# A change to a kernel

A Trainium2 kernel in Tile. Each change is traced through the code before it is run; then its result is given, and at the end why.

## The reference

~~~python
import jax, jax.numpy as jnp
from jax import lax
import numpy as np
D_MODEL = 1024
BATCH = 1
SEQ = 1024
DEPTH = 1
GRID_W = 64
D_MIX = D_MODEL
D_CONV = D_MIX // 2
D_ATTN = D_MIX - D_CONV
HEAD_DIM = 64
N_HEADS = D_ATTN // HEAD_DIM
CONV_WIDTH = 31
NA_ROWS = 8
NA_COLS = 16
D_FF = -(-8 * D_MODEL // (3 * 256)) * 256
D_IN = 2 * D_CONV + 3 * D_ATTN
EPS = 1e-6
kernel_name = "hybrid_conformer_conv_neighbourhood_attn_block"
def rms_norm(x, g):
    xf = x.astype(jnp.float32)
    y = xf * lax.rsqrt(jnp.mean(xf * xf, axis=-1, keepdims=True) + EPS)
    return (y * g.astype(jnp.float32)).astype(x.dtype)
def layer_norm(x, g, b):
    xf = x.astype(jnp.float32)
    mu = jnp.mean(xf, axis=-1, keepdims=True)
    xc = xf - mu
    y = xc * lax.rsqrt(jnp.mean(xc * xc, axis=-1, keepdims=True) + EPS)
    return (y * g.astype(jnp.float32) + b.astype(jnp.float32)).astype(x.dtype)
def conformer_conv(a, gate, dw_kernel, dw_bias, ln_g, ln_b):
    u = a * jax.nn.sigmoid(gate)
    pad = CONV_WIDTH // 2
    y = lax.conv_general_dilated(
        u, dw_kernel[:, None, :], window_strides=(1,), padding=[(pad, pad)],
        dimension_numbers=("NWC", "WIO", "NWC"), feature_group_count=u.shape[-1])
    y = y + dw_bias
    y = layer_norm(y, ln_g, ln_b)
    return jax.nn.silu(y)
def neighbourhood_attention(q, k, v, rpb):
    B, S, H, Dh = q.shape
    rows = S // GRID_W
    kh = min(NA_ROWS, rows)
    kw = NA_COLS
    qg = q.reshape(B, rows, GRID_W, H, Dh)
    kg = k.reshape(B, rows, GRID_W, H, Dh)
    vg = v.reshape(B, rows, GRID_W, H, Dh)
    cols = jnp.arange(GRID_W)
    col_start = jnp.clip(cols - kw // 2, 0, GRID_W - kw)
    col_idx = col_start[:, None] + jnp.arange(kw)[None, :]
    col_bias_idx = col_idx - cols[:, None] + (NA_COLS - 1)
    scale = Dh ** -0.5
    def row_block(r):
        row_start = jnp.clip(r - kh // 2, 0, rows - kh)
        q_r = lax.dynamic_index_in_dim(qg, r, axis=1, keepdims=False)
        k_rows = lax.dynamic_slice_in_dim(kg, row_start, kh, axis=1)
        v_rows = lax.dynamic_slice_in_dim(vg, row_start, kh, axis=1)
        k_win = k_rows[:, :, col_idx]
        v_win = v_rows[:, :, col_idx]
        s = jnp.einsum("bqhd,brqchd->bhqrc", q_r, k_win,
                       preferred_element_type=jnp.float32) * scale
        row_bias_idx = row_start + jnp.arange(kh) - r + (NA_ROWS - 1)
        bias = rpb[:, row_bias_idx][:, :, col_bias_idx]
        s = s + jnp.transpose(bias, (0, 2, 1, 3))[None].astype(jnp.float32)
        p = jax.nn.softmax(s, axis=(-2, -1))
        return jnp.einsum("bhqrc,brqchd->bqhd", p.astype(v_win.dtype), v_win)
    out = lax.map(row_block, jnp.arange(rows))
    return jnp.moveaxis(out, 0, 1).reshape(B, S, H * Dh)
def setup_inputs(seed: int = 0) -> dict:
    key = jax.random.key(seed)
    ks = jax.random.split(key, 16)
    f32 = jnp.float32
    n = lambda k, shape, s: (jax.random.normal(k, shape, f32) * s).astype(f32)
    return {
        "x": n(ks[0], (BATCH, SEQ, D_MODEL), 1.0),
        "norm1_g": 1.0 + n(ks[1], (DEPTH, D_MODEL), 0.02),
        "w_in": n(ks[2], (DEPTH, D_MODEL, D_IN), D_MODEL ** -0.5),
        "q_norm_g": 1.0 + n(ks[3], (DEPTH, HEAD_DIM), 0.02),
        "k_norm_g": 1.0 + n(ks[4], (DEPTH, HEAD_DIM), 0.02),
        "rpb": n(ks[5], (DEPTH, N_HEADS, 2 * NA_ROWS - 1, 2 * NA_COLS - 1), 0.1),
        "dw_kernel": n(ks[6], (DEPTH, CONV_WIDTH, D_CONV), CONV_WIDTH ** -0.5),
        "dw_bias": n(ks[7], (DEPTH, D_CONV), 0.02),
        "conv_ln_g": 1.0 + n(ks[8], (DEPTH, D_CONV), 0.02),
        "conv_ln_b": n(ks[9], (DEPTH, D_CONV), 0.02),
        "w_out": n(ks[10], (DEPTH, D_MIX, D_MODEL), D_MIX ** -0.5),
        "norm2_g": 1.0 + n(ks[11], (DEPTH, D_MODEL), 0.02),
        "w_gate": n(ks[12], (DEPTH, D_MODEL, D_FF), D_MODEL ** -0.5),
        "w_up": n(ks[13], (DEPTH, D_MODEL, D_FF), D_MODEL ** -0.5),
        "w_down": n(ks[14], (DEPTH, D_FF, D_MODEL), D_FF ** -0.5),
    }
def reference(x, norm1_g, w_in, q_norm_g, k_norm_g, rpb, dw_kernel, dw_bias,
              conv_ln_g, conv_ln_b, w_out, norm2_g, w_gate, w_up, w_down):
    B, S, _ = x.shape
    splits = [D_CONV, 2 * D_CONV, 2 * D_CONV + D_ATTN, 2 * D_CONV + 2 * D_ATTN]
    for l in range(DEPTH):
        h = rms_norm(x, norm1_g[l])
        z = h @ w_in[l]
        a, gate, q, k, v = jnp.split(z, splits, axis=-1)
        conv_out = conformer_conv(a, gate, dw_kernel[l], dw_bias[l],
                                  conv_ln_g[l], conv_ln_b[l])
        q = rms_norm(q.reshape(B, S, N_HEADS, HEAD_DIM), q_norm_g[l])
        k = rms_norm(k.reshape(B, S, N_HEADS, HEAD_DIM), k_norm_g[l])
        v = v.reshape(B, S, N_HEADS, HEAD_DIM)
        attn_out = neighbourhood_attention(q, k, v, rpb[l])
        mix = jnp.concatenate([conv_out, attn_out], axis=-1)
        x = x + mix @ w_out[l]
        h = rms_norm(x, norm2_g[l])
        x = x + (jax.nn.silu(h @ w_gate[l]) * (h @ w_up[l])) @ w_down[l]
    return x
_drawn_inputs = setup_inputs
def setup_inputs(seed=0):
    import zlib
    import numpy as np
    out = dict(_drawn_inputs(seed))
    spreads = {}
    factors = {'norm1_g': 5.151,
     'q_norm_g': 8.0,
     'k_norm_g': 8.0,
     'rpb': 5.783,
     'dw_bias': 11.391,
     'conv_ln_g': 19.796,
     'conv_ln_b': 19.197,
     'norm2_g': 4.093}
    for name, (base, spread) in spreads.items():
        noise = np.random.default_rng([zlib.crc32(name.encode()), seed]).standard_normal(out[name].shape)
        drawn = base * np.exp(spread * noise) if base else spread * noise
        out[name] = __import__('jax').numpy.asarray(drawn.astype(out[name].dtype))
    for name, factor in factors.items():
        out[name] = (out[name] * factor).astype(out[name].dtype)
    return out
~~~

## The kernel

This version passes the check below. Parts that the changes do not touch are left out, as marked.

~~~python
import numpy as np
import concourse.bass as bass
import concourse.tile as tile
from concourse import bacc, bass_utils, mybir
F32 = mybir.dt.float32
F32R = mybir.dt.float32r
I32 = mybir.dt.int32
AF = mybir.ActivationFunctionType
OP = mybir.AluOpType
PSUM = bass.MemoryType.PSUM
P = 128
D = 1024
S = 1024
KB = D // P
DC = 512
NH = 8
HD = 64
CW = 31
FF = 2816
FB = FF // P
EPS = 1e-6
NEG = -1e30
GW = 64
AR = 12
SIDE = ((16, 17, 18, 19, 20, 21, 22),) * 2 + ((16, 17, 18, 19, 20, 21, 22, 23, 24),) + (tuple(range(16, 28)),)
WIN = ((0, 24, 8), (8, 32, 0), (24, 32, 0), (40, 24, 0))
def layout(v):
# ... lines 28 to 35 left out
    pairs = [(k, d) for k in range(2) for d in range(2)]
    w4, g4 = [np.stack(w) for w in ([wq[k, d] for k, d in pairs], [gs[:, d, :, k] for k, d in pairs])]
    wd = f["w_down"].reshape(FB, P, D)
    par = np.concatenate([
# ... lines 40 to 47 left out
    out = {
# ... lines 49 to 52 left out
        "w4": w4.reshape(4, P, 2048),
        "g4": g4.reshape(4, P, 2048),
        "gu": gu.reshape(FB, 2, P, KB * P),
        "wd": wd,
# ... lines 57 to 61 left out
def body(tc, a):
    from contextlib import ExitStack
    with ExitStack() as ctx:
        build(ctx, tc, a)
def build(ctx, tc, a):
    nc = tc.nc
    pe, act, dve, pool = nc.tensor, nc.scalar, nc.vector, nc.gpsimd
    sb = ctx.enter_context(tc.tile_pool(name="sb", bufs=1))
    ps = ctx.enter_context(tc.tile_pool(name="ps", bufs=1, space=PSUM))
    ctx.enter_context(tc.manual_schedule())
    dr = ctx.enter_context(tc.tile_pool(name="dr", bufs=1, space=bass.MemoryType.DRAM))
    def T(tag, shape, bufs, name, dt=F32):
        return sb.tile(shape, dt, tag=tag, bufs=bufs, name=name)
    def G(name, dt=F32):
        return T("G", [P, 1024], 22, name, dt)
    def R(name):
        return T("R", [P, 1024], 3, name)
    def H(name, dt=F32):
        return T("H", [P, 4096], 6, name, dt)
    def ST(name, dt=F32):
        return T("st", [P, 512], 5, name, dt)
    def SM(name, n=8):
        return T("sm", [P, 8], 16, name)[:, :n]
    def lr(w):
        return w[:, :512], w[:, 512:]
    def mm(name):
        return ps.tile([P, 512], F32, tag="mm", bufs=4, name=name)
    def tp(name):
        return ps.tile([P, 512], F32, tag="tp", bufs=2, name=name)
    def cv(name):
        return ps.tile([P, 1024], F32, tag="cv", bufs=1, name=name)
    def split(hi, lo, src, sub=(pool,)):
        act.copy(hi, src)
        n = src.shape[-1] // len(sub)
        for i, eng in enumerate(sub):
            sl = slice(i * n, (i + 1) * n)
            eng.tensor_tensor(*[w[..., sl] for w in (lo, src, hi.bitcast(F32))], OP.subtract)
    def mac(acc, l, r, start, stop):
        (lh, ll), (rh, rl) = l, r
        pe.matmul(acc, lh, rh, start=start, stop=False, skip_group_check=True)
        pe.matmul(acc, lh, rl, start=False, stop=False, skip_group_check=True)
        pe.matmul(acc, ll, rh, start=False, stop=stop, skip_group_check=True)
    woven = []
    def weave():
        if woven:
            woven.pop(0)()
    def unravel():
        while woven:
            weave()
    chunks, raws = [], {}
    pos = [0, 0]
    def want(src, name, dst, sub=(pool,)):
        chunks.append((src, name, dst, sub))
    def issue():
        if pos[0] < len(chunks):
            src, name, _, _ = chunks[pos[0]]
            raws[pos[0]] = R(name + "r")
            d = raws[pos[0]]
            if len(src.shape) == 3:
                d = d.rearrange("p (k m) -> p k m", k=src.shape[1])
            nc.sync.dma_start(d, src)
            pos[0] += 1
    def take(n=1, ahead=True):
        for _ in range(n):
            i = pos[1]
            while pos[0] <= i:
                issue()
            _, _, dst, sub = chunks[i]
            hi, lo = dst()
            split(hi, lo, raws.pop(i), sub)
            pos[1] += 1
            if ahead and pos[0] < i + 4:
                issue()
    def take_parts(jobs, n=4, sub=pool, more=True):
        i = pos[1]
        hi, lo = chunks[i][2]()
        w = 1024 // n
        def part(o):
            sl = slice(o, o + w)
            split(hi[:, sl], lo[:, sl], raws[i][:, sl], (sub,))
            if o + w == 1024:
                raws.pop(i)
                if more:
                    issue()
        pos[1] += 1
        jobs.extend(lambda o=o: part(o) for o in range(0, 1024, w))
    def g_pair(name, into):
        def dst():
            hl = (G(name + "h", F32R), G(name + "l", F32R))
            into.append(hl)
            return hl
        return dst
# ... lines 154 to 163 left out
    BLK = {"B11": 0, "B12": 1, "B21": 2, "B22": 3}
    pw = {(w, n): dr.tile([P, 2048], F32, name=f"{w}{n}") for w in ("w4", "g4") for n in ("P1", "P2", "P3", "P4")}
    wq = {}
    def block(w, n):
        return a[w][BLK[n]] if n in BLK else pw[w, n]
    def sum_steps(w, parts):
        h = P // parts
        def put_(n, m, i):
            return lambda: nc.sync.dma_start(pw[w, n][i * h:i * h + h], block(w, m)[i * h:i * h + h])
        def add(n, m, i):
            return lambda: pool.dma_start(pw[w, n][i * h:i * h + h], block(w, m)[i * h:i * h + h], accum_op=OP.add,
                                          max_dma_last_dim=2048)
        both = range(parts)
        head = [put_(n, "B12", i) for n in ("P1", "P3") for i in both]
        head += [add(n, m, i) for n, m in (("P1", "B11"), ("P3", "B22")) for i in both]
        tail = [f(n, m, i) for n, l, r in (("P2", "P1", "B22"), ("P4", "P2", "B21"))
                for f, m in ((put_, l), (add, r)) for i in both]
        head.insert(7, tail.pop(0)) if parts == 2 else None
        return head + tail
    def wq_dst(n, j):
        def dst():
            if j == 0:
                wq[n] = H(f"w{n}", F32R)
            return [wq[n][:, o + j * 1024:o + j * 1024 + 1024] for o in (0, 2048)]
        return dst
# ... lines 189 to 193 left out
    FIRST, SECOND, ALL = slice(0, 256), slice(256, 512), slice(0, 512)
    def load_x(t):
        x_t[t] = G(f"x{t}")
        nc.sync.dma_start(x_t[t], a["x"][t * P:(t + 1) * P, :])
    def load_xt(h, kp, sl):
        if (h, kp) not in xr:
            xr[h, kp] = G(f"xt{h}{kp}").rearrange("p (k s) -> p k s", s=512)
        nc.sync.dma_start(xr[h, kp][:, :, sl], a["xt"][h, kp][:, :, sl])
# ... lines 202 to 222 left out
    t1 = [dr.tile([NH, 16, 15, ncol], F32, name=f"t1{ty}") for ty, ncol in enumerate((24, 32, 24))]
    tf = {(rh, ty): dr.tile([8, 16, NH, AR * t1[ty].shape[-1]], F32, name=f"tf{rh}{ty}")
          for rh in range(2) for ty in range(3)}
    def rstd_of(ss, scale, name):
        n = ss.shape[-1]
        sd = SM(name + "d", n)
        act.activation(sd, ss, AF.Sqrt, bias=eps, scale=scale)
        r = SM(name + "r", n)
        dve.reciprocal(r, sd)
        return r
    r1 = T("r1", [P, 8], 1, "r1")
    def h_split(h, k, sl):
        src = xr[h, k // 2][:, k % 2, sl]
        hi, lo = [w[:, k, sl] for w in hT[h]]
        act.activation(hi, src, AF.Copy, scale=g1[:, k:k + 1])
        dve.scalar_tensor_tensor(lo, src, g1[:, k:k + 1], hi.bitcast(F32), OP.mult, OP.subtract)
    def bn_sum(t, ss=None):
        st, mv = T("bn", [P, 2, 6], 2, f"sb{t}"), SM(f"sv{t}", 2)
        ss = SM(f"s1{t}", 1) if ss is None else ss
        for i in range(2):
            dve.bn_stats(st[:, i], x_t[t][:, i * 512:(i + 1) * 512])
        dve.bn_aggr(mv, st)
        dve.scalar_tensor_tensor(ss, mv[:, 0:1], mv[:, 0:1], mv[:, 1:2], OP.mult, OP.add)
        return ss, 1.0
    def sq_sum(t):
        ss = SM(f"s1{t}", 1)
        act.activation(cv(f"j{t}"), x_t[t], AF.Square, accum_out=ss)
        return ss, 1.0 / D
    def stats1(t):
        ss, scale = (bn_sum if t % 2 else sq_sum)(t)
        sd = SM(f"sd1{t}", 1)
        act.activation(sd, ss, AF.Sqrt, bias=eps, scale=scale)
        dve.reciprocal(r1[:, t:t + 1], sd)
    rb = []
    def r_rows(h):
        if not rb:
            rb.append(G("rb"))
        pt = tp(f"rb{h}")
        for i in range(4):
            pe.transpose(pt[:, i * P:(i + 1) * P], r1[:, 4 * h + i:4 * h + i + 1].to_broadcast([P, P]), ident)
        dve.tensor_copy(rb[0][:, h * 512:(h + 1) * 512], pt)
    def nat(n, t):
        z = mm(f"z{n}{t}")
        h, o = divmod(t * P, 512)
        for k in range(KB):
            mac(z, [q[:, k, o:o + P] for q in hT[h]],
                [q[:, (k % 2) * 512:(k % 2) * 512 + 512] for q in wn[n][k // 2]], k == 0, k == KB - 1)
            weave()
        return z
    u = []
    def span(t):
        lo, hi = max(0, 15 - t), min(S, S + 15 - t)
        return slice(lo, hi), slice(lo + t - 15, hi + t - 15)
    def conv_taps():
        for c in range(4):
            while len(u) <= c or not u[c][1]:
                yield False
            uc = u[c][0]
            acc = cv(f"cv{c}")
            dve.tensor_scalar(acc, uc, dwk[:, c, 15:16], dwb[:, c:c + 1], op0=OP.mult, op1=OP.add)
            yield True
            for t in range(CW):
                if t != 15 and t not in SIDE[c]:
                    o, i = span(t)
                    dve.scalar_tensor_tensor(acc[:, o], uc[:, i], dwk[:, c, t:t + 1], acc[:, o], OP.mult, OP.add)
                    yield True
            for _ in range(2 * len(SIDE[c])):
                if len(aside) <= c or not aside[c][1]:
                    side()
            dve.tensor_tensor(uc, acc, aside[c][0], OP.add)
            yield True
    aside = []
    def side_taps():
        for c in range(4):
            while len(u) <= c or not u[c][1]:
                yield
            uc = u[c][0]
            pa = G(f"pa{c}")
            aside.append([pa, False])
            for n, t in enumerate(SIDE[c]):
                o, i = span(t)
                if n == 0:
                    pool.memset(pa[:, S - 1:], 0.0)
                    act.activation(pa[:, o], uc[:, i], AF.Copy, scale=dwk[:, c, t:t + 1])
                else:
                    pr = G(f"pr{c}{t}")
                    act.activation(pr[:, o], uc[:, i], AF.Copy, scale=dwk[:, c, t:t + 1])
                    pool.tensor_tensor(pa[:, o], pa[:, o], pr[:, o], OP.add)
                aside[c][1] = n == len(SIDE[c]) - 1
                yield
    sides = side_taps()
    def side():
        next(sides, None)
    conv = conv_taps()
    def pump(n):
        for _ in range(n):
            if not next(conv, False):
                return
    qT, kT = H("qT").rearrange("p (c s) -> p c s", s=S), H("kT").rearrange("p (c s) -> p c s", s=S)
    def head_sq(n, t, z):
        sq, ss = ST(f"sq{n}{t}"), SM(f"s{n}{t}")
        r = r1[:, t:t + 1]
        if n == 0 or t < 4:
            act.activation(sq, z, AF.Square, scale=r)
            if n == 0:
                pump(1)
            dve.tensor_reduce(ss, sq.rearrange("p (h d) -> p h d", d=HD), mybir.AxisListType.X, OP.add)
        else:
            for h in range(NH):
                act.activation(sq[:, h * HD:(h + 1) * HD], z[:, h * HD:(h + 1) * HD], AF.Square, scale=r,
                               accum_out=ss[:, h:h + 1])
        sd = SM(f"d{n}{t}")
        act.activation(sd, ss, AF.Sqrt, bias=eps, scale=1.0 / HD)
        return sd
    def head_scale(n, t, z, sd):
        r = SM(f"r{n}{t}")
        dve.reciprocal(r, sd)
        dve.tensor_scalar(r, r, r1[:, t:t + 1], None, op0=OP.mult)
        zn = ST(f"zn{n}{t}")
        dve.tensor_tensor(zn.rearrange("p (h d) -> p h d", d=HD), z.rearrange("p (h d) -> p h d", d=HD),
                          r[:, :, None].to_broadcast([P, NH, HD]), OP.mult)
        return zn
    def head_T(n, t, zn):
        pt = tp(f"zt{n}{t}")
        for c in range(4):
            pe.transpose(pt[:, c * P:(c + 1) * P], zn[:, c * P:(c + 1) * P], ident)
        if n == 0:
            q5 = qT.rearrange("p c (h b i j) -> p c h b i j", h=2, b=4, j=16)
            p5 = pt.rearrange("p (c i b j) -> p c i b j", c=4, i=2, j=16)
            for i in range(2):
                act.activation(q5[:, :, t // 4, :, 2 * (t % 4) + i, :], p5[:, :, i], AF.Copy, scale=qgs)
        else:
            act.activation(kT[:, :, t * P:(t + 1) * P], pt.rearrange("p (c s) -> p c s", s=P), AF.Copy, scale=kg)
    vd = dr.tile([S, 512], F32, name="vd")
    def value_out(t, z):
        vs = ST(f"vs{t}")
        act.activation(vs, z, AF.Copy, scale=r1[:, t:t + 1])
        nc.scalar.dma_start(vd[t * P:(t + 1) * P, :], vs)
    pend = []
    def step(post=None, n_taps=4):
        todo = pend[:]
        pend.clear()
        if post is not None:
            pend.append(post)
        behind()
        for f in todo:
            f(n_taps)
        if not todo:
            pump(n_taps)
        side()
    def head_post(n, t, z):
        def f(n_taps):
            sd = head_sq(n, t, z)
            pump(1 if n == 0 else 2)
            zn = head_scale(n, t, z, sd)
            pump(1)
            woven.extend([lambda: None] * 7)
            woven.append(lambda: head_T(n, t, zn))
            if n == 0:
                side()
        return f
    def glu_step(c, h, part, accs, extra=None):
        acc = accs[part] = mm(f"gl{c}{h}{part}")
        w = [q.rearrange("p (k m) -> p k m", m=P) for q in wag[1 - part, c][0]]
        for k in range(KB):
            mac(acc, [q[:, k, :] for q in w], [q[:, k, :] for q in hT[h]], k == 0, k == KB - 1)
            weave()
        if extra:
            extra(0)
        def gate(n_taps):
            sg = accs["sg"] = ST(f"sg{c}{h}")
            row = rb[0][:, h * 512:(h + 1) * 512]
            dve.tensor_tensor(sg, acc, row, OP.mult)
            act.activation(sg, sg, AF.Sigmoid)
            dve.tensor_tensor(sg, sg, row, OP.mult)
            pump(n_taps - 1)
        def val(n_taps):
            if h == 0:
                u.append([G(f"u{c}"), False])
            dve.tensor_tensor(u[c][0][:, h * 512:(h + 1) * 512], acc, accs["sg"], OP.mult)
            u[c][1] = h == 1
            pump(3)
        step((gate, val)[part])
    aside_dma = []
    def bias_tables():
        neg = G("neg")
        pool.memset(neg, NEG)
        def fill1(ty):
            n = 15 * t1[ty].shape[-1]
            nc.sync.dma_start(t1[ty].rearrange("h j u b -> (h j) (u b)"), neg[:, :n])
        def fill2(rh, ty):
            n = 3 * AR * t1[ty].shape[-1] if ty != 1 else 2 * AR * 32
            for o in range(0, NH * AR * t1[ty].shape[-1], n):
                w = min(n, NH * AR * t1[ty].shape[-1] - o)
                nc.sync.dma_start(tf[rh, ty].rearrange("i j h c -> (i j) (h c)")[:, o:o + w], neg[:, :w])
        def run(ty, j):
            b0, shift = ((max(j - 8, 0), 15), (j, 7), (min(j, 8), 7))[ty]
            o = b0 - j + shift
            nc.sync.dma_start(t1[ty][:, j, :, b0:b0 + 16], a["rpb"][:, :, o:o + 16])
        def rows_of(rh, ty, i):
            ncol = t1[ty].shape[-1]
            a0 = max(i - 4, 0) if rh == 0 else min(i, 4)
            u0 = a0 - i + (7 if rh == 0 else 3)
            nc.sync.dma_start(tf[rh, ty][i, :, :, a0 * ncol:(a0 + 8) * ncol],
                              t1[ty][:, :, u0:u0 + 8, :].rearrange("h j u b -> j h (u b)"))
        for ty in (0, 2, 1):
            fill1(ty)
        for ty in (0, 2, 1):
            aside_dma.extend(lambda ty=ty, j=j: run(ty, j) for j in range(16))
            for rh in range(2):
                aside_dma.append(lambda rh=rh, ty=ty: fill2(rh, ty))
        for ty in (0, 2, 1):
            for rh in range(2):
                aside_dma.extend(lambda rh=rh, ty=ty, i=i: rows_of(rh, ty, i) for i in range(8))
    def behind(n=6):
        for _ in range(n):
            if aside_dma:
                aside_dma.pop(0)()
    def project(n, t, post):
        z = nat(n, t)
        step(post(n, t, z))
    zs = [mm(f"z1{t}") for t in range(2)]
    for kp in range(4):
        parts = []
        take_parts(parts, 2, dve)
        for j in range(2):
            h_split(0, 2 * kp + j, FIRST)
            parts[j]()
        if kp == 0:
            for q in range(4):
                load_xt(0, q, SECOND)
            load_x(0)
            load_x(1)
        if kp == 2:
            load_x(2)
            load_x(3)
        for j in range(2):
            for t in range(2):
                k = 2 * kp + j
                mac(zs[t], [q[:, k, t * P:(t + 1) * P] for q in hT[0]],
                    [q[:, j * 512:(j + 1) * 512] for q in wn[1][kp]], k == 0, k == KB - 1)
    for k in range(KB):
        h_split(0, k, SECOND)
    stats1(0)
    stats1(1)
    pend.extend(head_post(1, t, zs[t]) for t in range(2))
    project(1, 2, head_post)
    stats1(2)
    stats1(3)
    take(1, False)
    for q in range(4):
        load_xt(1, q, ALL)
    project(1, 3, head_post)
    for t in range(4, 8):
        load_x(t)
    take(1)
    r_rows(0)
    for k in range(4):
        h_split(1, k, ALL)
    accs = {}
    glu_step(0, 0, 0, accs)
    for k in range(4, KB):
        h_split(1, k, ALL)
    ss = SM("s14", 4)
    for t in range(4, 8):
        bn_sum(t, ss[:, t - 4:t - 3])
    act.activation(ss, ss, AF.Sqrt, bias=eps)
    dve.reciprocal(r1[:, 4:], ss)
    glu_step(0, 0, 1, accs)
    accs = {}
    glu_step(0, 1, 0, accs)
    glu_step(0, 1, 1, accs, lambda _: r_rows(1))
    for t in range(4, 8):
        project(1, t, head_post)
        if t in (4, 6):
            take()
        if t == 4:
            bias_tables()
    for c in range(1, 4):
        for h in range(2):
            accs = {}
            for part in range(2):
                glu_step(c, h, part, accs)
                if c < 3 and part == 0 or c == 3 and (h, part) != (1, 1):
                    take(2 if c == 3 and h == part == 0 else 1)
    steps = sum_steps("w4", 2)
    late_steps = sum_steps("g4", 1)
    def aside_sum():
        if steps:
            steps.pop(0)()
    def gate_sum(n=1):
        for _ in range(n):
            late_steps.pop(0)()
    for t in range(8):
        project(0, t, head_post)
        if t % 2:
            aside_sum()
        if t % 2 == 0:
            take()
    def table(rh, ty):
        n = AR * t1[ty].shape[-1]
        src = tf[rh, ty].rearrange("i j h c -> (i j) (h c)")
        if rh == 0 and ty == 0:
            parts = [(G(f"tab{k}")[:, :n * min(3, NH - 3 * k)], 3 * k) for k in range(3)]
        else:
            parts = [(H(f"tab{rh}{ty}")[:, :NH * n], 0)]
        heads = []
        for w, h0 in parts:
            nc.sync.dma_start(w, src[:, h0 * n:h0 * n + w.shape[-1]])
            heads += [w[:, o:o + n] for o in range(0, w.shape[-1], n)]
        return heads
    vwt, vw = {}, {}
    def load_vw(cb, g):
        c0, ncol, _ = WIN[cb]
        if g % 2 == 0:
            vwt[cb, g // 2] = G(f"vw{cb}{g}").rearrange("p (g d) -> p g d", d=512)
        vw[cb, g] = vwt[cb, g // 2][:4 * ncol, g % 2, :]
        nc.sync.dma_start(vw[cb, g], vd.rearrange("(r c) d -> r c d", c=GW)[g * 4:g * 4 + 4, c0:c0 + ncol, :])
    k4 = kT.rearrange("p c (r w) -> p c r w", w=GW)
    order = [(rh, cb) for cb in (0, 3, 1, 2) for rh in range(2)]
    tab, es, pTs, os_, at, sums, pp = {}, {}, {}, {}, {}, {}, {}
    def score_mm(i):
        s_, hp = divmod(i, 4)
        rh, cb = order[s_]
        t = rh * 4 + cb
        c0, ncol, _ = WIN[cb]
        out = []
        for hh in range(2):
            s = mm(f"s{i}{hh}")[:, :AR * ncol]
            pe.matmul(s, qT[hh * HD:(hh + 1) * HD, hp, t * P:(t + 1) * P],
                      k4[hh * HD:(hh + 1) * HD, hp, rh * 4:rh * 4 + AR, c0:c0 + ncol], start=True, stop=True)
            out.append(s)
        return out
    def score_exp(i, ss):
        s_, hp = divmod(i, 4)
        rh, cb = order[s_]
        n = AR * WIN[cb][1]
        e = es[i] = G(f"e{i}").rearrange("p (h n) -> p h n", h=2)[:, :, :n]
        rs = SM(f"rs{i}", 2)
        for hh in range(2):
            mx = SM(f"mx{i}{hh}", 1)
            dve.tensor_tensor_reduce(out=e[:, hh], in0=ss[hh], in1=tab[rh, cb][2 * hp + hh], scale=-1.0,
                                     scalar=3.0e38, op0=OP.add, op1=OP.min, accum_out=mx)
            act.activation(e[:, hh], e[:, hh], AF.Exp, bias=mx, scale=-1.0, accum_out=rs[:, hh:hh + 1])
        sums[i] = rs
    def score_norm(i):
        rs = sums.pop(i)
        dve.reciprocal(rs, rs)
        for hh in range(2):
            pool.tensor_scalar(es[i][:, hh], es[i][:, hh], rs[:, hh:hh + 1], 1.0, op0=OP.mult, op1=OP.mult)
    def flip(i):
        s_, hp = divmod(i, 4)
        m = 4 * WIN[order[s_][1]][1]
        pp[i] = cv(f"p{i}")
        for hh in range(2):
            pt = pp[i][:, hh * 512:hh * 512 + 384]
            for g in range(3):
                pe.transpose(pt[:m, g * P:(g + 1) * P], es[i][:, hh, g * m:(g + 1) * m], ident)
        pTs[i] = G(f"pT{i}").rearrange("p (n h q) -> p n h q", h=2, q=P)[:m, :3]
    def flip_out(i, hh):
        m = pTs[i].shape[0]
        (dve.tensor_copy, act.copy)[hh](pTs[i][:, :, hh], pp[i][:m, hh * 512:hh * 512 + 384].rearrange(
            "p (n q) -> p n q", q=P))
    def weigh(i):
        s_, hp = divmod(i, 4)
        rh, cb = order[s_]
        if hp == 0:
            os_[s_] = tp(f"o{s_}").rearrange("p (c q) -> p c q", c=4)
        for g in range(3):
            for hh in range(2):
                c = (2 * hp + hh) * HD
                pe.matmul(os_[s_][hh * HD:(hh + 1) * HD, hp], vw[cb, rh + g][:, c:c + HD], pTs[i][:, g, hh],
                          start=g == 0, stop=g == 2)
    rowf, diff, a11 = [], [], {}
    def evac_hi(s_):
        rh, cb = order[s_]
        if rh == 0:
            if not rowf:
                rowf.extend(G(f"rf{j}").rearrange("p (c b q) -> p c b q", c=2, b=4) for j in range(2))
            for j in range(2):
                act.copy(rowf[j][:, :, cb], os_[s_][:, 2 * j:2 * j + 2])
        else:
            a11[cb] = [w.rearrange("p (c q) -> p c q", c=4) for w in lr(G(f"a11{cb}", F32R))]
            act.copy(a11[cb][0], os_[s_])
    def evac_lo(s_, js=(0, 1)):
        rh, cb = order[s_]
        if rh == 0:
            return
        if not diff:
            diff.extend(G(f"df{j}").rearrange("p (c b q) -> p c b q", c=2, b=4) for j in range(2))
        for j in js:
            cs = slice(2 * j, 2 * j + 2)
            hi, lo = [w[:, cs] for w in a11[cb]]
            dve.tensor_tensor(lo, os_[s_][:, cs], hi.bitcast(F32), OP.subtract)
            dve.tensor_tensor(diff[j][:, :, cb], os_[s_][:, cs], rowf[j][:, :, cb], OP.subtract)
    def value(t):
        if t % 2 == 0 or t > 4:
            aside_sum()
        z = nat(2, t)
        step(lambda n_taps: (value_out(t, z), pump(n_taps)))
    jobs = []
    def load_window(cb):
        for g in range(4):
            load_vw(cb, g)
# ... lines 627 to 650 left out
    xd = dr.tile([S, D], F32, name="xd")
    x2, xn, qop = {}, {}, {}
    def lhs(p, c, cb):
        if p == "n1":
            return [w[:, c] for w in a11[cb]]
        q, o = qop[LHS[p]], c * 512 + cb * P
        return [q[:, o:o + P], q[:, 2048 + o:2048 + o + P]]
    LHS = {"n7": "Q3", "n4": "A22", "n6": "Q2", "n5": "Q1", "n2": "A12", "n3": "Q4"}
    RHS = {"n1": "B11", "n7": "P3", "n4": "P4", "n6": "P2", "n5": "P1", "n2": "B21", "n3": "B22"}
    CB = (0, 3, 1, 2)
    def proj(p, cb, acc, cs=range(4), start=True):
        w = wq[RHS[p]]
        for c in cs:
            mac(acc, lhs(p, c, cb), [w[:, o + c * 512:o + c * 512 + 512] for o in (0, 2048)],
                start and c == 0, c == 3)
            weave()
    def q_split(n, f, j, eng):
        if j == 0:
            qop[n] = H(n, F32R)
        split(*[qop[n][:, o + j * 1024:o + j * 1024 + 1024] for o in (0, 2048)],
              f[j].rearrange("p c b q -> p (c b q)"), (eng,))
    wide = [None] * 3
    def four(name):
        n = len(wide)
        wide.append(lr(cv(name)) if n % 4 == 0 else wide[n - 2] if n % 4 == 2 else None)
        return tp(name) if n % 2 else wide[n][n % 4 // 2]
    def conv_T(t):
        y = mm(f"y{t}")
        for c in range(4):
            pe.transpose(y[:, c * P:(c + 1) * P], u[c][0][:, t * P:(t + 1) * P], ident)
        return y
    mvs = par[:, 8:24].rearrange("p (t n) -> p t n", n=2)
    rc = par[:, 24:32]
    def conv_norm(t):
        y = conv_T(t)
        st6 = SM(f"bs{t}", 6)
        dve.bn_stats(st6, y)
        dve.bn_aggr(mvs[:, t], st6)
        if t % 2 == 0:
            xh.extend(lr(G(f"xh{t}")))
        act.copy(xh[t], y)
    def rsqrt(out, v, name):
        n = v.shape[-1]
        w, g, q = SM(name + "w", n), SM(name + "g", n), SM(name + "q", n)
        dve.tensor_scalar(w, v, EPS, None, op0=OP.add)
        dve.tensor_scalar(g.bitcast(I32), w.bitcast(I32), 1, None, op0=OP.logical_shift_right)
        dve.tensor_scalar(g.bitcast(I32), g.bitcast(I32), -1.0, float(0x5F3759DF), op0=OP.mult, op1=OP.add)
        yield
        for i in range(3):
            if i == 2:
                yield
            dve.tensor_tensor(q, g, g, OP.mult)
            dve.scalar_tensor_tensor(q, q, 0.25 ** i, w, OP.mult, OP.mult)
            dve.scalar_tensor_tensor(g, q, -3.0, g, OP.add, OP.mult)
        dve.tensor_scalar(out, g, -0.125, None, op0=OP.mult)
        yield
    def conv_scale(t, eng):
        eng.tensor_scalar(xh[t], xh[t], mvs[:, t, 0:1], rc[:, t:t + 1], op0=OP.subtract, op1=OP.mult)
    def conv_silu(h, c):
        y = four(f"z{h}{c}")
        for i in range(4):
            pe.transpose(y[:, i * P:(i + 1) * P], xh[4 * h + i][:, c * P:(c + 1) * P], ident)
        act.activation(y, y, AF.Silu, bias=lnb[:, c:c + 1], scale=lng[:, c:c + 1])
        n = ("A22", "A12")[h]
        if c == 0:
            qop[n] = H(n, F32R)
        tiles = lambda w: w.rearrange("p (b i j) -> p i b j", b=4, j=16)
        hi, lo = [tiles(qop[n][:, o + c * 512:o + c * 512 + 512]) for o in (0, 2048)]
        y4 = y.rearrange("p (i b j) -> p i b j", b=4, j=16)
        split(hi, lo, y4, (dve,))
        if h == c == 0:
            tails.append(lambda: conv_diff(h, c, y4))
        else:
            conv_diff(h, c, y4)
    tails = []
    def conv_diff(h, c, y4):
        tiles = lambda w: w.rearrange("p (b i j) -> p i b j", b=4, j=16)
        d, r = [tiles(w[c // 2][:, c % 2].rearrange("p b q -> p (b q)")) for w in (diff, rowf)]
        dve.tensor_tensor(d, y4, d, OP.subtract if h else OP.add)
        if h == 0:
            dve.tensor_tensor(r, r, y4, OP.subtract)
    def rows(ap, t):
        rh, cb = divmod(t, 4)
        return ap.rearrange("(h i w) d -> h i w d", h=2, w=GW)[rh, :, cb * 16:cb * 16 + 16, :]
    def load_x2(t):
        x2[t] = G(f"x2{t}")
        nc.sync.dma_start(x2[t], rows(a["x"], t))
    def put(t, d, acc, op=OP.add, eng=dve):
        w = x2[t][:, d * 512:(d + 1) * 512]
        eng.tensor_tensor(w, w, acc, op)
    xh, pb = [], {}
    def fill(*cs):
        if 0 not in pb:
            pb[0] = mm("n10")
        proj("n1", 0, pb[0], cs)
    def read(p, cb):
        acc = pb[cb]
        if p == "n1":
            put(4 + cb, 0, acc)
            put(4 + cb, 1, acc, OP.subtract)
        elif p == "n7":
            put(cb, 1, acc, OP.subtract)
            put(cb, 0, acc)
        elif p in ("n4", "n6"):
            put(cb, 0, acc, OP.add if p == "n4" else OP.subtract)
        elif p == "n5":
            put(cb, 1, acc)
            put(4 + cb, 1, acc)
            norm2(cb)
        elif p == "n2":
            put(4 + cb, 0, acc)
        else:
            put(4 + cb, 1, acc)
            norm2(4 + cb)
    for i in range(2, 32 + 2):
        if i == 5:
            tab[0, 1] = tab[0, 2] = table(0, 1)
        if i == 9:
            tab[1, 1] = tab[1, 2] = table(1, 1)
        if i in (6, 12):
            load_window(i // 6)
        if i in (13, 17, 21, 25):
            take_parts(jobs, more=i < 21)
        if i in (2, 4, 9, 11, 16, 18):
            aside_sum()
        if i in (3, 6, 13, 21, 28):
            gate_sum()
        if i in (32, 33):
            issue()
        if i < 32:
            ss = score_mm(i)
        if i >= 32:
            fill(*((0, 1) if i == 32 else (2,)))
        if i < 33:
            score_norm(i - 1)
        flip(i - 2)
        flip_out(i - 2, 1)
        if i < 32:
            score_exp(i, ss)
        flip_out(i - 2, 0)
        if i % 3 == 0 and i < 27:
            conv_norm(i // 3 - 1)
        if i == 25:
            root = rsqrt(rc, mvs[:, :, 1], "rc")
        if 25 <= i < 28:
            next(root)
        if 28 <= i < 32:
            conv_scale(2 * i - 56, dve)
            conv_scale(2 * i - 55, dve)
        if i == 33:
            act.activation(warm, eps, AF.Silu)
            conv_silu(0, 0)
        if i > 2:
            weigh(i - 3)
            if i % 4 == 2:
                evac_hi(i // 4 - 1)
            elif i > 6 and i % 4 in (0, 3):
                evac_lo((i + 1) // 4 - 2, (0,) if i % 4 == 3 else (1,))
        if jobs:
            jobs.pop(0)()
    fill(3)
    sd2 = {}
    def norm2(t):
        nc.sync.dma_start(xd[t * P:(t + 1) * P, :], x2[t])
        ss = SM(f"s2{t}", 1)
        act.activation(cv(f"jk{t}"), x2[t], AF.Square, accum_out=ss)
        sd2[t] = SM(f"r2{t}d", 1)
        act.activation(sd2[t], ss, AF.Sqrt, bias=eps, scale=1.0 / D)
    def norm2_out(t):
        r = SM(f"r2{t}r", 1)
        dve.reciprocal(r, sd2[t])
        xn[t] = G(f"xn{t}")
        dve.scalar_tensor_tensor(xn[t], x2[t], r, g2b, OP.mult, OP.mult)
    HK, QF = KB // 2, FB // 2
    raws2, top, tsum = {}, {}, {}
    ms = [m + h * QF for m in range(QF) for h in range(2)]
    SRC = {"m6": "P2", "m5": "P1", "m7": "P3", "m3": "B22", "m4": "P4"}
    firsts = [(i, None) for i in range(4)] + [(p, pr) for pr in range(2) for p in SRC]
    queue = firsts + [(i, j) for i in range(4, FB) for j in range(2)]
    def next_raw():
        if queue:
            n, j = key = queue.pop(0)
            raws2[key] = R(f"gu{n}{j}")
            if n in SRC:
                src = block("g4", SRC[n])[64 * j:64 * j + 64].rearrange("(i r) (h e) -> (r h) i e", i=2, h=4)
                nc.sync.dma_start(raws2[key].rearrange("p (i e) -> p i e", i=2), src)
            else:
                nc.sync.dma_start(raws2[key], a["gu"][ms[n], j or 0])
    def t_sums(i, ns):
        (b11, b21), (b12, b22) = lr(raws2[i, 0]), lr(raws2[i, 1])
        for n in ns:
            if n in (1, 3):
                tsum[i, n // 2] = G(f"ts{i}{n}")
            p1, p2 = lr(tsum[i, 0])
            o, l, r = ((p1, b11, b12), (p2, p1, b22), (None, b12, b22), (None, p2, b21))[n - 1]
            dve.tensor_tensor(lr(tsum[i, 1])[n - 3] if o is None else o, l, r, OP.add)
    ORDER = ("m1", "m6", "m2", "m5", "m7", "m3", "m4")
    products = [(i, p) for k in (0, 2) for p in ("m1", "m2") for i in (k, k + 1)]
    products += [(i, p) for k in (0, 2) for p in SRC for i in (k, k + 1)]
    products += [(i, p) for i in range(4, FB) for p in ORDER]
    tasks = list(products)
    def prep(n=1):
        for _ in range(n):
            if not tasks:
                return
            i, p = tasks.pop(0)
            top[i, p] = lr(G(f"t{i}{p}", F32R))
            if i < 4:
                key = (i, None) if p in ("m1", "m2") else (p, i // 2)
                src = lr(raws2[key])[p == "m2" if p in ("m1", "m2") else i % 2]
                last = p == "m2" or p in SRC and i % 2
            else:
                if p in ("m1", "m6"):
                    t_sums(i, (1, 2) if p == "m1" else (3, 4))
                b = {"m1": (0, 0), "m2": (0, 1), "m3": (1, 1)}.get(p)
                n = {"m5": 0, "m6": 1, "m7": 2, "m4": 3}.get(p)
                src = lr(raws2[i, b[0]])[b[1]] if b else lr(tsum[i, n // 2])[n % 2]
# ... lines 868 to 870 left out
                next_raw()
    h2 = []
    sn, sop, xT = {}, {}, {}
    def s_sum(t, ns, eng):
        (x11, x12), (x21, x22) = lr(xT[t]), lr(xT[t + 4])
        for n in ns:
            if n == 1:
                sn[t] = G(f"sn{t}")
            s1, s2 = lr(sn[t])
            if n == 4:
                if not s4:
                    s4.extend(G(f"s4{j}").rearrange("p (k s) -> p k s", s=512) for j in range(2))
                for j in range(2):
                    eng.tensor_tensor(s4[j][:, :, t * P:(t + 1) * P], *[w[:, j * 256:(j + 1) * 256].rearrange(
                        "p (k s) -> p k s", s=P) for w in (x12, s2)], OP.subtract)
                continue
            o, l, r = ((s1, x21, x22), (s2, x11, s1), (x21, x11, x21))[n - 1]
            eng.tensor_tensor(o, l, r, OP.subtract)
    s4 = []
    def s_rows(n, t):
        return {"S1": lambda: sn[t][:, :512], "S2": lambda: sn[t][:, 512:], "S3": lambda: xT[t + 4][:, :512],
                "A22": lambda: xT[t + 4][:, 512:]}[n]()
    def s_split(n, t, eng=dve):
        if n == "S4":
            if t == 0:
                q = [lr(G(f"S4{i}", F32R)) for i in range(HK)]
                sop[n] = [[w[h] for w in q] for h in range(2)]
            split(sop[n][0][t], sop[n][1][t], s4[t // 2][:, t % 2], (eng,))
            return
        if n not in sop:
            q = H(n, F32R).rearrange("p (w k s) -> p w k s", w=2, s=512)
            sop[n] = [[q[:, h, i] for i in range(HK)] for h in range(2)]
            sop[n, "all"] = [q[:, h] for h in range(2)]
        split(*[w[:, :, t * P:(t + 1) * P] for w in sop[n, "all"]],
              s_rows(n, t).rearrange("p (k s) -> p k s", s=P), (eng,))
    rest = []
    def turn(t, j):
        if not h2:
            h2.extend(H(f"h2{w}", F32R).rearrange("p (k s) -> p k s", s=512) for w in range(2))
        pt = (tp, mm)[j](f"t2{t}{j}")
        for i in range(4):
            kb = 4 * j + i
            pe.transpose(pt[:, i * P:(i + 1) * P], xn[t][:, kb * P:(kb + 1) * P], ident)
        if j == 0:
            xT[t] = G(f"xT{t}")
        w = lr(xT[t])[j]
        if t < 4:
            hi, lo = [q[:, 4 * j:4 * j + 4, t * P:(t + 1) * P] for q in h2]
            p3 = pt.rearrange("p (k s) -> p k s", s=P)
            act.copy(hi, p3)
            act.copy(w, pt)
            rest.append(lambda: dve.tensor_tensor(lo, p3, hi.bitcast(F32), OP.subtract))
        else:
            act.copy(w, pt)
    g2b = G("g2b")
    nc.sync.dma_start(g2b, a["g2"].to_broadcast([P, D]))
    skip = lambda: None
    cs = {}
    def weaves(n, **at):
        row = [[] for _ in range(n)]
        for k, fs in at.items():
            row[int(k[1:])].extend(fs if isinstance(fs, (list, tuple)) else [fs])
        woven.extend(lambda fs=fs: [f() for f in fs] for fs in row)
    def QS(n, f, j, eng):
        return lambda: q_split(n, f, j, eng)
    def C(h, c):
        return lambda: conv_silu(h, c)
    def N(t):
        return lambda: norm2_out(t)
    def U(t, j):
        return lambda: turn(t, j)
    def SS(t, *ns, eng=dve):
        return lambda: s_sum(t, ns, eng)
    def SP(n, t, eng=dve):
        return lambda: s_split(n, t, eng)
    lo2 = lambda: rest.pop(0)()
    def group(p, cbs=CB):
        for cb in cbs:
            more = p in ("n7", "n5")
            if not more:
                pb[cb] = mm(f"{p}{cb}")
            proj(p, cb, pb[cb], start=not more)
            read(p, cb)
    for cb in CB:
        load_x2(4 + cb)
    weaves(12, s0=lambda: (weigh(31), evac_hi(7), evac_lo(7)), s1=QS("Q3", diff, 0, pool), s2=lambda: tails.pop()(), s3=lambda: read("n1", 0),
           s4=QS("Q3", diff, 1, pool), s6=C(0, 1), s10=take)
    group("n1", CB[1:])
    for cb in CB:
        load_x2(cb)
    gate_sum()
    weaves(16, s1=C(0, 2), s5=take, s9=C(0, 3), s13=QS("Q2", diff, 0, pool))
    group("n7")
    weaves(16, s0=C(1, 0), s2=QS("Q2", diff, 1, pool), s4=take, s6=C(1, 1), s9=take, s12=QS("Q1", rowf, 0, pool))
    group("n4")
    gate_sum()
    weaves(16, s0=C(1, 2), s2=take, s5=C(1, 3), s7=QS("Q1", rowf, 1, pool), s10=take, s13=QS("Q4", diff, 0, pool))
    group("n6")
    weaves(16, s1=take, s3=QS("Q4", diff, 1, pool), s6=take, s9=N(0), s13=N(3))
    group("n5")
    gate_sum()
    while pos[0] < len(chunks):
        issue()
    for _ in range(3):
        next_raw()
    weaves(16, s0=take, s1=[N(1), U(0, 0)], s2=U(0, 1), s3=[lo2, lo2], s4=U(3, 0), s5=[U(3, 1), N(2)], s6=[lo2, lo2],
           s7=U(1, 0), s8=U(1, 1), s9=[lo2, lo2, prep], s10=[U(2, 0), take], s11=U(2, 1), s12=[lo2, lo2], s13=prep)
    group("n2")
    weaves(16, s3=prep, s7=prep, s9=N(4), s12=U(4, 0), s13=[U(4, 1), N(7)], s15=SS(0, 1, 2))
    group("n3")
    sop["A11"], sop["A12"] = ([[w[:, o + k] for k in range(HK)] for w in h2] for o in (0, HK))
    plan = {
        0: dict(s0=U(7, 0), s1=[U(7, 1), N(5)], s2=SP("S2", 0), s3=SS(3, 1, 2)),
        1: dict(s0=U(5, 0), s1=[U(5, 1), N(6)], s2=SP("S2", 3), s3=SS(1, 1, 2)),
        2: dict(s0=U(6, 0), s1=[U(6, 1), lambda: act.activation(warm, eps, AF.Silu)], s2=SP("S2", 1), s3=SS(2, 1, 2)),
        3: dict(s0=SP("S2", 2), s2=SP("S1", 0), s3=SP("S1", 3)),
        4: dict(s0=SP("S1", 1), s1=SP("S1", 2), s2=SS(0, 3), s3=SS(3, 3)),
        5: dict(s0=SS(1, 3), s1=SS(2, 3), s2=SS(0, 4, eng=pool), s3=SS(3, 4, eng=pool)),
        6: dict(s0=SS(1, 4, eng=pool), s1=SS(2, 4, eng=pool), s3=SP("S3", 0)),
        7: dict(s1=SP("S3", 3), s3=SP("S3", 1)),
        8: dict(s1=SP("S3", 2)),
        9: dict(s1=SP("S4", 0), s3=SP("S4", 1)),
        10: dict(s1=SP("S4", 2)),
        11: dict(s1=SP("S4", 3)),
        12: dict(s1=SP("A22", 0), s3=SP("A22", 1)),
        13: dict(s1=SP("A22", 2), s3=SP("A22", 3)),
    }
    sd = dr.tile([QF, P, 7 * 512], F32, name="sd")
    LEFT = {"m1": "A11", "m2": "A12", "m3": "S4", "m4": "A22", "m5": "S1", "m6": "S2", "m7": "S3"}
    gt, bank, sl, u2, late = {}, {}, {}, {}, []
    def product(i, p):
        w = {"m1": "A", "m2": "A", "m7": "D", "m4": "D"}.get(p, "B")
        if p in ("m1", "m6", "m7"):
            bank[i, w] = (tp if w == "D" else mm)(f"{w}{i}")
        acc, (th, tl), s = bank[i, w], top.pop((i, p)), sop[LEFT[p]]
        for k in range(HK):
            mac(acc, [q[:, k * P:(k + 1) * P] for q in (th, tl)], [s[h][k] for h in range(2)],
                k == 0 and p in ("m1", "m6", "m7"), k == HK - 1)
            weave()
        return acc
    def evac(i, p, acc):
        if p == "m1":
            gt[i] = G(f"g{i}")
        l, r = lr(gt[i])
        if p == "m1":
            act.copy(l, acc)
        elif p == "m6":
            u2[i] = ST(f"u2{i}")
            dve.tensor_tensor(u2[i], acc, l, OP.subtract)
        elif p == "m2":
            if i < 4 and i % 2 == 0:
                sl[i], sl[i + 1] = lr(G(f"sl{i}"))
            elif i > 3:
                sl[i] = acc
            act.activation(sl[i], acc, AF.Silu)
        elif p == "m5":
            dve.tensor_tensor(r, acc, l, OP.subtract)
        elif p == "m7":
            dve.tensor_tensor(r, r, acc, OP.subtract)
        elif p == "m3":
            dve.tensor_tensor(l, acc, l, OP.subtract)
            dve.tensor_tensor(l, sl[i], l, OP.mult)
            keep(i, 0, l)
        else:
            dve.tensor_tensor(acc, acc, u2[i], OP.subtract)
            act.activation(acc, acc, AF.Silu)
            def f():
                dve.tensor_tensor(r, acc, r, OP.mult)
                keep(i, 1, r)
            late.append(f)
    kept = {}
    def keep(i, j, w):
        k, h = divmod(i, 2)
        kept[h, j] = w
        if (j, h) != (1, 0):
            c = {(0, 0): 4, (0, 1): 5, (1, 1): 6}[j, h]
            nc.sync.dma_start(sd[k][:, c * 512:(c + 1) * 512], w)
        seen.add((i, j))
        if all((2 * k + hh, jj) in seen for hh in range(2) for jj in range(2)):
            g11, g21, g12, g22 = kept[0, 0], kept[0, 1], kept[1, 0], kept[1, 1]
            q = [G(f"sd{k}{n}") for n in range(2)]
            (s1, s2), (s3, s4) = lr(q[0]), lr(q[1])
            def f(n):
                o, x, y, op = ((s1, g21, g22, OP.add), (s2, s1, g11, OP.subtract),
                               (s3, g11, g21, OP.subtract), (s4, g12, s2, OP.subtract))[n]
                dve.tensor_tensor(o, x, y, op)
                if n in (1, 3):
                    nc.sync.dma_start(sd[k][:, n // 2 * 1024:n // 2 * 1024 + 1024], q[n // 2])
            extra.extend(lambda n=n: f(n) for n in range(4))
    seen, extra = set(), []
    SEQ = ("m1", "m2", "m6", "m5", "m7", "m3", "m4")
    COL = {"m1": 4, "m2": 5, "m6": 1, "m5": 0, "m7": 2, "m3": 3, "m4": 6}
    items = [(p, k) for p in SEQ for k in range(QF)]
    wd, sraw, blk, t2, ops, om = {}, {}, {}, {}, {}, {}
    def load_wd(k, h):
        if k not in wd:
            wd[k] = G(f"wd{k}")
        nc.sync.dma_start(wd[k][:, h * 512:(h + 1) * 512], a["wd"][k, :, h * 512:(h + 1) * 512])
# ... lines 1069 to 1083 left out
    def t2_at(k):
        if 0 not in t2:
            t2[0] = H("t2")
        return (t2[0] if k < 8 else om["m1"])[:, k % 8 * 512:k % 8 * 512 + 512]
# ... lines 1088 to 1111 left out
    def prep_items(n):
        for _ in range(n):
            prep_item(n_prep[0])
            n_prep[0] += 1
    for n, (i, p) in enumerate(products):
# ... lines 1117 to 1120 left out
        if late and p != "m4":
            late.pop(0)()
        if extra and p in ("m2", "m5", "m7", "m6"):
            extra.pop(0)()
        prep()
        if i == FB - 1 and p in ("m2",):
# ... lines 1127 to 1130 left out
    while late:
        late.pop(0)()
    while extra:
        extra.pop(0)()
    GA = [mm(f"A{t}d") for t in range(4)]
    GB = [tp("B0d"), tp("B1d"), *lr(cv("B2d"))]
    res = {}
    def load_res(p, t):
        tok, d = {"m2": (0, 0), "m3": (0, 1), "m4": (1, 0), "m7": (1, 1)}[p]
        res[p, t] = ST(f"res{p}{t}")
        nc.sync.dma_start(res[p, t], xd[(4 * tok + t) * P:(4 * tok + t + 1) * P, d * 512:(d + 1) * 512])
    def store(p, t, w):
        tok, d = {"m2": (0, 0), "m3": (0, 1), "m4": (1, 0), "m7": (1, 1)}[p]
        (nc.scalar if p == "m4" else nc.sync).dma_start(
            rows(a["out"], 4 * tok + t)[:, :, d * 512:(d + 1) * 512], w)
    def quarter(w, o, t):
        return w[:, o + t * 512:o + t * 512 + 512]
# ... lines 1148 to 1166 left out
    def add_res(p, t):
        w = {"m7": quarter(om["u"], 2048, t), "m3": quarter(om["m1"], 2048, t), "m4": quarter(om["u"], 0, t)}[p]
        pool.tensor_tensor(w, w, res[p, t], OP.add)
    def down(n, t):
        p, k = items[n]
        acc, q = (GA if p in ("m1", "m2", "m7", "m4") else GB)[t], ops[n]
        mac(acc, [q[:, h, t * P:(t + 1) * P] for h in range(2)], [q[:, 2 + h] for h in range(2)],
            k == 0 and p in ("m1", "m6", "m7"), k == QF - 1)
# ... lines 1175 to 1197 left out
def kernel(**inputs):
    arrays = layout(inputs)
    nc = bacc.Bacc("TRN2", target_bir_lowering=False, num_devices=1)
    aps, ins = {}, {}
    for k, v in arrays.items():
        ins[f"in_{k}"] = v
        aps[k] = nc.dram_tensor(f"in_{k}", v.shape, mybir.dt.from_np(v.dtype), kind="ExternalInput").ap()
    aps["out"] = nc.dram_tensor("out_0_dram", (S, D), F32, kind="ExternalOutput").ap()
    with tile.TileContext(nc) as tc:
        body(tc, aps)
    r = bass_utils.run_bass_kernel_spmd(nc, [ins], core_ids=[0])
    return r.results[0]["out_0_dram"][None]
~~~

## The check

Each version is built for the chip and then run in the instruction-level simulator with its race detector on. The run must end, and the outputs must be finite and agree with the reference within bounds. A version can fail by a data race, a semaphore race, a deadlock, NaN or inf, wrong values, a read of memory that it has not written, or a refusal by the build. The simulator fills memory that was never written with NaN and refuses most reads of bytes that still belong to an earlier tile. Tile gives a tile its slot at its first write; tiles of one tag take their slots in the order in which the code first writes them, while other ready work may be reordered; a deadlock over slots is found when the kernel is built.

## Change 1, to the kernel above

~~~diff
--- before.py
+++ after.py
@@ -359,7 +359,11 @@
         act.activation(vs, z, AF.Copy, scale=r1[:, t:t + 1])
         nc.scalar.dma_start(vd[t * P:(t + 1) * P, :], vs)
     pend = []
+    gate_steps, n_steps = sum_steps("g4", 1), [0]
     def step(post=None, n_taps=4):
+        n_steps[0] += 1
+        if n_steps[0] in (2, 3, 5, 6, 8, 10, 12, 14):
+            gate_steps.pop(0)()
         todo = pend[:]
         pend.clear()
         if post is not None:
@@ -506,13 +510,9 @@
                 if c < 3 and part == 0 or c == 3 and (h, part) != (1, 1):
                     take(2 if c == 3 and h == part == 0 else 1)
     steps = sum_steps("w4", 2)
-    late_steps = sum_steps("g4", 1)
     def aside_sum():
         if steps:
             steps.pop(0)()
-    def gate_sum(n=1):
-        for _ in range(n):
-            late_steps.pop(0)()
     for t in range(8):
         project(0, t, head_post)
         if t % 2:
@@ -771,10 +771,8 @@
             load_window(i // 6)
         if i in (13, 17, 21, 25):
             take_parts(jobs, more=i < 21)
-        if i in (2, 4, 9, 11, 16, 18):
+        if i in (2, 4, 9, 11, 21, 23):
             aside_sum()
-        if i in (3, 6, 13, 21, 28):
-            gate_sum()
         if i in (32, 33):
             issue()
         if i < 32:
@@ -958,17 +956,14 @@
     group("n1", CB[1:])
     for cb in CB:
         load_x2(cb)
-    gate_sum()
     weaves(16, s1=C(0, 2), s5=take, s9=C(0, 3), s13=QS("Q2", diff, 0, pool))
     group("n7")
     weaves(16, s0=C(1, 0), s2=QS("Q2", diff, 1, pool), s4=take, s6=C(1, 1), s9=take, s12=QS("Q1", rowf, 0, pool))
     group("n4")
-    gate_sum()
     weaves(16, s0=C(1, 2), s2=take, s5=C(1, 3), s7=QS("Q1", rowf, 1, pool), s10=take, s13=QS("Q4", diff, 0, pool))
     group("n6")
     weaves(16, s1=take, s3=QS("Q4", diff, 1, pool), s6=take, s9=N(0), s13=N(3))
     group("n5")
-    gate_sum()
     while pos[0] < len(chunks):
         issue()
     for _ in range(3):
~~~

### Trace

1. The hunks, in order.
   - Hunk 1 adds `gate_steps, n_steps = sum_steps("g4", 1), [0]` before `step`. Inside `step` it adds a counter and a pop at counts 2, 3, 5, 6, 8, 10, 12, 14. It touches the DRAM tiles `g4P1` to `g4P4`, the sync queue and the Pool DMA queue.
   - Hunk 2 removes `late_steps` and `gate_sum`.
   - Hunk 3 moves two `aside_sum` calls from i = 16, 18 to i = 21, 23 (DRAM `w4` tiles). It also removes the five `gate_sum` calls at i = 3, 6, 13, 21, 28.
   - Hunk 4 removes three `gate_sum` calls, before `n7`, before `n6` and after `n5`.
   - No SBUF tile, PSUM bank, tag or shape is added.

2. Hunk 1, what the list holds. With `parts = 1`, h = 128 and `both = range(1)`. `head` is put P1<-B12, put P3<-B12, add P1+=B11, add P3+=B22. `tail` is put P2<-P1, add P2+=B22, put P4<-P2, add P4+=B21. `head.insert(7, ...)` applies only to `parts == 2`. That makes eight closures, and the tuple in `step` has eight counts. The removed calls were 5 + 3 = 8, so all eight steps ran before and the list emptied exactly.

3. Question: are there at least 14 `step` calls, and does the 14th come before the first reader?
   - `project(1, 2, ...)` and `project(1, 3, ...)` are counts 1 and 2.
   - The four c = 0 `glu_step` calls are 3 to 6.
   - `project(1, t)` for t = 4..7 gives 7 to 10.
   - c = 1..3 with two h and two parts gives 12 more, 11 to 22.
   - So put P1 falls at `project(1, 3)`, put P3 at glu(0,0,0), add P1 at glu(0,1,0), and add P3 at glu(0,1,1). Put P2 falls at `project(1, 5)`, add P2 at `project(1, 7)`, put P4 at glu(1,0,1), and add P4 at glu(1,1,1).
   - Calls past 14 match no count, so there is no pop from an empty list.

4. Names at build time. `sum_steps`, `pw` and `block` are defined before `conv_taps`, well above the new line. `pw` allocates all eight DRAM tiles, and `a["g4"]` is an input. The first call of `step` comes after `gate_steps` is bound, because the first `project` runs after the `zs` loop. The local `steps` for `w4` is a different name. Could an unprinted line still use `gate_sum` or `late_steps`? Eight printed calls already consumed the eight-element list. A further executed pop would have raised an IndexError in the version that passes. That closes it.

5. Data order among the eight DMAs. Each add reads and rewrites the rows its put wrote; put P2 reads P1 after `add` P1; put P4 reads P2 after `add` P2.
   - The Trainium skill's DMA page warns that DMAs on the same queue are not ordered in completion, and that an accumulate beside another access of the same bytes loses writes. A full semaphore wait is therefore needed at each link.
   - The tiles come from the `dr` pool, so the accesses are recorded as RAW, WAR and WAW on tile accesses, and the waits are generated from the new program positions. The chain has no hand-written wait that stayed behind.
   - The closures are popped in list order, so each producer precedes its consumer in trace order: put P1 (count 2) before add P1 (5) before put P2 (8) before add P2 (10) before put P4 (12) before add P4 (14).
   - `put P1` and `put P3` write distinct tiles and read an input, so they need no mutual order.

6. Question: can the earlier position deadlock? `add P1` sits in Pool's in-order stream and may wait for sync's put P1. `put P2` sits on sync and may wait for Pool's add P1. Every one of these waits points to an instruction traced earlier. The new DMAs allocate no slot in `G`, `R` or `H`, so they do not wait for a later release. For these data waits, an argument by trace position thus admits no cycle: the earliest unfinished instruction always has its producers done. Neighbours such as `split` on Pool and the `behind()` DMAs on sync are delayed but depend on nothing later. No explicit increment or wait was edited.

7. Legality of the moved operands. The add is still `pool.dma_start(..., accum_op=OP.add, max_dma_last_dim=2048)` on fp32 DRAM [128, 2048], issued from GpSimd. The skill's DMA page ties accumulation to exactly that path. The put is a plain copy from SP. Only the place changes, not the operands, so size and descriptor counts per DMA are as before.

8. Readers of `g4`. `next_raw` reads `block("g4", SRC[n])`, and its first printed calls are the three after `group("n5")`. The queue starts with four `gu` chunks, and the P2, P1, P3 and P4 reads follow. All eight writers are now traced in the first projection phase, far ahead. In the old code the last one was traced just before those calls. The producer still precedes the reader, and the tile dependency carries the completion wait.

9. Hunk 3, the `w4` steps. With `parts = 2` there are 16. After the insertion, indices 0..3 are puts P1, P1, P3, P3; 4, 5 add P1; 6 add P3 half 0; 7 put P2 half 0; 8 add P3 half 1; 9 put P2 half 1; 10, 11 add P2; 12, 13 put P4; 14, 15 add P4.
   - `aside_sum` runs at odd t of `project(0, t)` for four steps, in `value` at t = 0, 2, 4, 5, 6, 7 for six, then six in the loop: 16.
   - i = 2, 4 do add P2, i = 9, 11 do put P4, and i = 21, 23 now do add P4 on halves 0 and 1.

10. Question: is any raw load of `w4P4` traced before i = 23? The takes before attention are four `take_parts`, twelve `take` and four more, so chunk 20 would start the `wq` chunks. The `want` lines themselves are left out. The parts started at i = 13, 17, 21, 25 consume four chunks; fourteen `wq` chunks match 4 + 10 later takes in the order B11, P3, P4, P2, P1, B21, B22 of `RHS`.
    - Loads are issued when the last part finishes and `more=i < 21` holds: end of i = 16 and end of i = 20. Then come i = 32 and 33.
    - If one load ran far ahead, P3 (chunk 22) would already be issued in `project(0, 6)`, when only put P1 and one put P3 exist, and the sums would be wrong in the passing version. So `pos[0]` is at most 22 there.
    - The two loads at 16 and 20 then reach at most chunks 22 and 23, both P3, whose adds (indices 6, 8) precede the loop's calls.
    - P4, chunks 24 and 25, is issued at i = 32, 33 at the earliest. That is nine iterations after the last add.

11. Correction to the scope of step 10: the exact lead depends on unprinted first `issue` calls, but a smaller lead only moves P4 later. The bound holds in the harmful direction. P2, P1, B21 and B22 come after P4 in the list and their steps are not moved.

12. Hunk 4. The removed `gate_sum` calls carried no barrier, only DMAs on `g4` tiles. The `w4` loads and the `x2` loads beside them do not read those tiles.

13. Weighing. The counts balance (8 of 8, 16 of 16), writers precede readers under the same names, no slot use changes, and the operands are the same. The riskiest new access is the later `add` of `w4P4` at i = 21, 23 against its load, closed by `if i in (32, 33): issue()`. For `g4` it is `put P2` against `add P1`, closed by the counts 8 after 5 together with the tracked DRAM tile. The forecast is that the version passes.

Verdict before the run: it passes the check (chance of passing: 92 in 100).

### Result

The version passed the check.

## Why change 1 passed

A near version produced NaN or inf:

~~~text
NonfiniteError: g4P4_72 has 131072 nan elements, 100%
~~~

From that version to this one:

~~~diff
--- before.py
+++ after.py
@@ -360,5 +360,9 @@
         nc.scalar.dma_start(vd[t * P:(t + 1) * P, :], vs)
     pend = []
+    gate_steps, n_steps = sum_steps("g4", 1), [0]
     def step(post=None, n_taps=4):
+        n_steps[0] += 1
+        if n_steps[0] in (2, 3, 5, 6, 8, 10, 12, 14):
+            gate_steps.pop(0)()
         todo = pend[:]
         pend.clear()
@@ -507,11 +511,7 @@
                     take(2 if c == 3 and h == part == 0 else 1)
     steps = sum_steps("w4", 2)
-    late_steps = sum_steps("g4", 1)
     def aside_sum():
         if steps:
             steps.pop(0)()
-    def gate_sum(n=1):
-        for _ in range(n):
-            late_steps.pop(0)()
     for t in range(8):
         project(0, t, head_post)
@@ -772,8 +772,6 @@
         if i in (13, 17, 21, 25):
             take_parts(jobs, more=i < 21)
-        if i in (2, 4, 9, 11, 16, 18):
+        if i in (2, 4, 9, 11, 21, 23):
             aside_sum()
-        if i in (3, 6, 13, 21, 28):
-            gate_sum()
         if i in (32, 33):
             issue()
~~~

The easiest place to break is the count of pops. `sum_steps("g4", 1)` gives eight closures, and P4 exists only after the last two (put from P2, then add B21). The line that keeps it right is `if n_steps[0] in (2, 3, 5, 6, 8, 10, 12, 14):`: eight counts, all reached by glu(1,1,1), before the first `next_raw`.

The near version still has `late_steps` and the pops at `if i in (3, 6, 13, 21, 28):`. It must already lack the three later `gate_sum()` calls, since this version has none and the lines between the two delete none. Five pops do put P1, put P3, add P1, add P3 and put P2. Add P2, put P4 and add P4 never run.

The message names `g4P4_72`, all NaN, with 131072 elements. That is 64 × 2048, the half that `next_raw` reads through `[64 * j:64 * j + 64]`, so that load is the likely reader. P2 would also lack B22 there (not run).

The deciding rule comes from the check and the message: memory never written holds NaN. Order inside the chain rests on Tile's tracking of the `dr` tiles. The DMA skill page says the queue alone gives no such order.

On a chip. No chip run of this version is shown, and a pass in the simulator leaves that open.

The trace in hindsight. The forecast was right. Steps 2 and 3 decided it: eight closures, eight counts, and the 14th `step` at glu(1,1,1). The recounts agree: 16 `w4` steps with add P4 last, 20 chunks before `wq`, and ten later takes. Step 9 takes the six pops in `value` on left-out call lines. Step 10 rests on left-out `want` lines and on reasoning back from the passing version to bound `pos[0]` at 22. The pass settles for the simulator that moving the P4 adds to i = 21, 23 is early enough. The near version's NaN confirms that a chain that stops before put P4 shows up at the `g4P4` read.

To carry over. When calls that pop a list of DMA steps are moved or removed, count the pops that remain against the list's length, and check that the last producer of each DRAM tile is still issued before its first load.
